# A change to a kernel

A Trainium2 kernel in raw Bass. Each change is traced through the code before it is run; then its result is given, and at the end why.

## The inputs

From the reference program:

~~~python
D_MODEL = 1024
BATCH = 1
SEQ = 256
DEPTH = 2
DEC_BATCH = 8
DEC_SEQ = 16
PAST_LEN = 256
CHUNK = 64
N_HEADS = 16
HEAD_DIM = D_MODEL // N_HEADS
D_FF = 2816
CONV_K = 31
N_A = DEPTH // 2
N_B = DEPTH - N_A
N_SUB = 3
ALPHA = float((2 * DEPTH) ** 0.25)
BETA = float((8 * DEPTH) ** -0.25)
Q_BLOCK = 128
LN_EPS = 1e-5
kernel_name = 'yoco_conformer_fox_stream_step'
_drawn_inputs = setup_inputs
def setup_inputs(seed: int = 0) -> dict:
    key = jax.random.key(seed)
    ks = jax.random.split(key, 40)
    n = lambda i, shape, s: jax.random.normal(ks[i], shape, jnp.float32) * s
    D = D_MODEL
    return {
        'x_prompt': n(0, (BATCH, SEQ, D), 1.0),
        'x_sample': n(1, (DEC_BATCH, DEC_SEQ, D), 1.0),
        'cache_conv': n(2, (N_A, DEC_BATCH, CONV_K - 1, D), 0.5),
        'cache_k': n(3, (DEC_BATCH, PAST_LEN, N_HEADS, HEAD_DIM), 1.0),
        'cache_v': n(4, (DEC_BATCH, PAST_LEN, N_HEADS, HEAD_DIM), BETA),
        'cache_logf': jax.nn.log_sigmoid(3.0 + n(5, (DEC_BATCH, PAST_LEN, N_HEADS), 1.0)),
        'c_prompt': n(6, (BATCH, D), 1.0),
        'c_sample': n(7, (DEC_BATCH, D), 1.0),
        'w_ada': n(8, (DEPTH, D, N_SUB * 3 * D), 0.1 * D ** -0.5),
        'b_ada': n(9, (DEPTH, N_SUB * 3 * D), 0.01),
        'ln_g': 1.0 + n(10, (DEPTH, N_SUB, D), 0.01),
        'ln_b': n(11, (DEPTH, N_SUB, D), 0.01),
        'ffn_w_gate': n(12, (DEPTH, 2, D, D_FF), D ** -0.5),
        'ffn_w_up': n(13, (DEPTH, 2, D, D_FF), D ** -0.5),
        'ffn_w_down': n(14, (DEPTH, 2, D_FF, D), BETA * D_FF ** -0.5),
        'pw1_w': n(15, (N_A, D, 2 * D), D ** -0.5),
        'pw1_b': n(16, (N_A, 2 * D), 0.01),
        'dw_w': n(17, (N_A, CONV_K, D), CONV_K ** -0.5),
        'dw_b': n(18, (N_A, D), 0.01),
        'conv_ln_g': 1.0 + n(19, (N_A, D), 0.01),
        'conv_ln_b': n(20, (N_A, D), 0.01),
        'pw2_w': n(21, (N_A, D, D), BETA * D ** -0.5),
        'pw2_b': n(22, (N_A, D), 0.01),
        'w_ada_kv': n(23, (D, 2 * D), 0.1 * D ** -0.5),
        'b_ada_kv': n(24, (2 * D,), 0.01),
        'w_k': n(25, (D, D), D ** -0.5),
        'w_v': n(26, (D, D), BETA * D ** -0.5),
        'w_f': n(27, (D, N_HEADS), D ** -0.5),
        'b_f': jnp.linspace(1.0, 6.0, N_HEADS, dtype=jnp.float32) + n(28, (N_HEADS,), 0.01),
        'w_q': n(29, (N_B, D, D), D ** -0.5),
        'w_o': n(30, (N_B, D, D), BETA * D ** -0.5),
    }
def setup_inputs(seed=0):
    import zlib
    import numpy as np
    out = dict(_drawn_inputs(seed))
    spreads = {}
    factors = {'cache_logf': 8.0,
     'b_ada': 3.721,
     'pw1_b': 5.351,
     'dw_b': 8.0,
     'conv_ln_g': 8.0,
     'conv_ln_b': 8.0,
     'pw2_b': 7.823,
     'b_ada_kv': 3.964}
    for name, (base, spread) in spreads.items():
        noise = np.random.default_rng([zlib.crc32(name.encode()), seed]).standard_normal(out[name].shape)
        drawn = base * np.exp(spread * noise) if base else spread * noise
        out[name] = __import__('jax').numpy.asarray(drawn.astype(out[name].dtype))
    for name, factor in factors.items():
        out[name] = (out[name] * factor).astype(out[name].dtype)
    return out
~~~

## The kernel

This version passes the check below. Parts that the changes do not touch are left out, as marked.

~~~python
from contextlib import ExitStack
import numpy as np
import concourse.bass as bass
from concourse import mybir
F32 = mybir.dt.float32
F32R = mybir.dt.float32r
ALU = mybir.AluOpType
ACT = mybir.ActivationFunctionType
AX = mybir.AxisListType
P = 128
D = 1024
KT = D // P
SEQ = 256
DB, DS = 8, 16
T = SEQ + DB * DS
FF = 2816
FT = FF // P
PAST = 256
# ... lines 19 to 25 stand in the diff
UR = UROW - 2
NG = 1 + DB
ALPHA = float(4 ** 0.25)
EPS = 1e-5
UNIT = 1024
RING = 4
NB32 = T // 32
DOWN_K = ((0, 8), (8, 7), (15, 7))
def down_parts(dd):
    return DOWN_K if dd == 0 else DOWN_K[::-1]
FFN_UNITS = 2 * FT + 3 * KT
NK = PAST + DS
NEG = -1e30
U_FFN0 = 0
U_PW1 = U_FFN0 + FFN_UNITS
U_PW2 = U_PW1 + 2 * KT
U_FFN1 = U_PW2 + KT
U_K = U_FFN1 + FFN_UNITS
U_V = U_K + KT
U_FFN2 = U_V + KT
# ... lines 46 to 65 left out
_par("dw_b", KT)
_par("dw_rest", REST * KT)
# ... lines 68 to 74 left out
NCUM, NCS = DB * NK + SEQ, DB * NK
# ... lines 76 to 97 left out
def build_program(nc, W, ADA0, ADA, par_d, con_d, x_d, c_d, conv_d, cw_d, kt_d, v_d, lf_d, wf_d,
                  y_o, kT_o, v_o, lf_o, conv_o, nc_d):
    with ExitStack() as ctx:
        place = [(nc.sbuf_base + 31) // 32 * 32]
        def at(name, shape, offset, dt=F32):
            return nc.alloc_sbuf_tensor_at(name, shape, dt, offset=offset)
        def sb(name, shape, dt=F32):
            n = int(np.prod(shape[1:])) * 4
            o = place[0]
            place[0] += (n + 31) // 32 * 32
            return at(name, shape, o, dt)
        def sem(name):
            return ctx.enter_context(nc.semaphore(name))
        xa = sb("xa", [P, KT, T])
        z = sb("z", [P, KT, T])
        hH = sb("hH", [P, KT, T], F32R)
        hL = sb("hL", [P, KT, T], F32R)
        raw = sb("raw", [P, RING, UNIT])
        wH = sb("wH", [P, RING, UNIT], F32R)
        wL = sb("wL", [P, RING, UNIT], F32R)
        araw = sb("araw", [P, 2, 2, 512])
        hid = place[0]
        hidH = sb("hidH", [P, FT, T], F32R)
        hidL = sb("hidL", [P, FT, T], F32R)
        BLK = KT * T * 4
# ... lines 123 to 130 stand in the diff
        conv_st = at("conv_st", [P, KT - 1, HIST * NG], o4)
        assert o4 + 4 * KT * DB * HIST <= hid + 3 * BLK and o4 + 4 * (KT - 1) * HIST * NG <= hid + 3 * BLK
        assert o4 + 56 * UW <= hid + 2 * FT * T * 4
        kvH = at("kvH", [P, KT, T], hid, F32R)
        kvL = at("kvL", [P, KT, T], hid + BLK, F32R)
        kv32 = at("kv32", [P, KT, T], hid + 2 * BLK)
        kF = at("kF", [P, KT, T], hid + 3 * BLK)
        vS = at("vS", [P, 3, D], hid + 4 * BLK)
        hH_off = hH.manual_sbuf_range[0]
        lfA = at("lfA", [H, NCUM], hH_off)
        lfS = lfA[:, 0:DB * NK].rearrange("h (b n) -> h b n", b=DB)
        lfP = lfA[:, DB * NK:NCUM]
        hL_off = hL.manual_sbuf_range[0]
        piece_at = {"raw": araw, "H": at("gapH", [P, 3, 2, 512], hH_off), "L": at("gapL", [P, 3, 2, 512], hL_off),
                    "Z": at("gapZ", [P, 2, 2, 512], z.manual_sbuf_range[0] + 4096),
                    "D": at("gapD", [P, 6, 2, 512], hid), "E": at("gapE", [P, 4, 2, 512], hid + 4 * BLK)}
        lf_l = at("lf_l", [H, T], hL_off)
        lf_m = at("lf_m", [H, T], hL_off + 4 * T)
        lf_e = at("lf_e", [H, T], hL_off + 8 * T)
        lf_g = at("lf_g", [H, T], hL_off + 12 * T)
        lf_n = at("lf_n", [H, T], hL_off + 16 * T)
        q32 = at("q32", [P, KT, T], hid)
        KA = at("KA", [P, KT, SEQ], hid + 12288)
        VA = at("VA", [P, 2, D], hid + 20480)
        qP = at("qP", [P, 2, 2, SEQ], hid + 28672)
        Kn = at("Kn", [P, KT, DB * DS], araw.manual_sbuf_range[0])
        KTb = at("KTb", [P, 2, KT, PAST], hid + 32768)
        Vb = at("Vb", [P, 2, 2, D], hid + 49152)
# ... lines 159 to 166 left out
        qbd = sb("qbd", [P, 2, KT, 2 * DS])
        u4_own = sb("u4_own", [P, UW])
        u4_low = at("u4_low", [P, UW], craw.manual_sbuf_range[0])
        assert craw.manual_sbuf_range[0] + 4 * UW <= u4_own.manual_sbuf_range[0]
# ... lines 171 to 180 left out
        epS = sb("epS", [P, 2, DB * DS])
        zs = sb("zs", [P, T])
        rstd = sb("rstd", [P, T])
        mS = sb("mS", [P, T])
        vC = sb("vC", [P, 3, NB32])
        cS = sb("cS", [P, T])
# ... lines 187 to 197 left out
        ncX, ncXL = at("ncX", [P, NCX], sqs.manual_sbuf_range[0]), at("ncXL", [P, NCX], rstd.manual_sbuf_range[0])
        ncXH = at("ncXH", [P, NCX], mS.manual_sbuf_range[0], F32R)
# ... lines 200 to 202 left out
        tapsT = at("tapsT", [P, QUADS, P], tmp.manual_sbuf_range[0])
        sg_off = sg.manual_sbuf_range[0]
        conv_end = at("conv_end", [P, HIST * NG], sg_off)
        prS = [at("prS0", [P, NK], sg_off), at("prS1", [P, 512], sg_off + 4 * NK), at("prS2", [P, NK], hid + 65536),
# ... lines 207 to 209 left out
        gap_c = [at(f"gapC{i}", [P, 2, 512], offset) for i, offset in enumerate(
            (tmp.manual_sbuf_range[0], hid + 4 * KT * UW, o4 + 32 * UW, o4 + 32 * UW + 4096))]
        assert tmp.manual_sbuf_range[0] + 4096 <= zs.manual_sbuf_range[0]
        z0R = at("z0R", [P, T], cS.manual_sbuf_range[0], F32R)
        wfR = at("wfR", [P, KT, 3, H], hid + 65536, F32R)
# ... lines 215 to 217 left out
        bank = [ctx.enter_context(nc.psum_tensor(f"bank{i}", [P, 512], F32)) for i in range(8)]
        MEAN, VAR, ADB = bank[6], bank[4], bank[7]
        def pcol(name, c=0, n=1):
            a = PAR[name][0]
            return par[:, bass.ds(a + c, n)]
        par_in, wf_in, con_in, c_in, convc_in, lf_in, conv_out = (sem(n) for n in (
            "par_in", "wf_in", "con_in", "c_in", "convc_in", "lf_in", "conv_out"))
        x_in = [sem(f"x_in{i}") for i in range(4)]
        quarter_in = [sem(f"quarter_in{i}") for i in range(4)]
        land_in = [sem(f"land_in{i}") for i in range(FIRST_CHUNKS)]
        w_in = [sem(f"w_in{i}") for i in range(RING)]
        w_hi = sem("w_hi")
        w_lo = sem("w_lo")
        w_used = sem("w_used")
        piece_in = {p: sem(f"{p}_in") for p in ("raw0", "raw1", "Z0", "Z1", *GAP_B, *GAP_C, *GAP_E, *GAP_F, "H0", "H1", "D0", "D1")}
        a0_mm, a0_tv, a0_mod = (sem(n) for n in ("a0_mm", "a0_tv", "a0_mod"))
        a_mm, a_tv, a_mod = (sem(n) for n in ("a_mm", "a_tv", "a_mod"))
        cact_ok, scaled_par, zeroed = sem("cact_ok"), sem("scaled_par"), sem("zeroed")
        z_ready = sem("z_ready")
        c_mm, cs_done, xc_done, xcp_done, y0_done, z0_round = (sem(n) for n in (
            "c_mm", "cs_done", "xc_done", "xcp_done", "y0_done", "z0_round"))
        sq_done, sqs_done, ys_done, mean_ok, var_ok = (sem(n) for n in (
            "sq_done", "sqs_done", "ys_done", "mean_ok", "var_ok"))
        ms_done, sd_done = sem("ms_done"), sem("sd_done")
        vr_done, zc_done, zn_done = (sem(n) for n in ("vr_done", "zc_done", "zn_done"))
        mt_done, moments_done, root_done = (sem(n) for n in ("mt_done", "moments_done", "root_done"))
        ab0_done, ab_done, hp_done, hs1_done, hs_done, hh_done, hl_done, xa_done = (sem(n) for n in (
            "ab0_done", "ab_done", "hp_done", "hs1_done", "hs_done", "hh_done", "hl_done", "xa_done"))
        sm_done = sem("sm_done")
        gm_done = sem("gm_done")
        ep1_done = sem("ep1_done")
        sg_done, prod, hidh, hidl = (sem(n) for n in ("sg_done", "prod", "hidh", "hidl"))
# ... lines 250 to 256 stand in the diff
        kv_out, nc_out, fin_out = sem("kv_out"), sem("nc_out"), sem("fin_out")
        nc_parts, conr_done, ncp_in, ncs_in, ncr_done, ncx_in, ncx_out = (sem(n) for n in (
            "nc_parts", "conr_done", "ncp_in", "ncs_in", "ncr_done", "ncx_in", "ncx_out"))
        q_done, qp_done, qbd_done, nc_zero = (sem(n) for n in ("q_done", "qp_done", "qbd_done", "nc_zero"))
        ka_in, va_in, kn_in = sem("ka_in"), sem("va_in"), sem("kn_in")
        sk_in, sv_in = ([sem(f"{n}{i}") for i in range(2)] for n in ("sk_in", "sv_in"))
        turn_mm, turned = sem("turn_mm"), sem("turned")
        s_mm, nm_done, p_done, ri_done, pn_done, t_mm, pt_done, pv_mm, pv_free = (sem(n) for n in (
            "s_mm", "nm_done", "p_done", "ri_done", "pn_done", "t_mm", "pt_done", "pv_mm", "pv_free"))
        y_done = sem("y_done")
        TAP_PLACE = ((0, 0), (1, 0), (0, 1), (1, 1), (0, 2), (2, 0), (0, 3), (1, 2))
        GATE_VEC = [V_L0 + 2, V_L0 + 5, V_L0 + 8, V_L1 + 2, V_L1 + 5, V_L1 + 8]
        MODS = [(-1, 0, V_L0, False), (0, 1, V_L0 + 3, False), (2, 2, V_L0 + 6, False),
                (3, 3, V_KV, True), (3, 3, V_L1, False), (4, 4, V_L1 + 3, False), (5, 5, V_L1 + 6, False)]
        LAST_MEANS, LAST_BANKS = 3, (0, 1, 2, 3, 7)
        VECTOR_STREAMS = 1
        FIRST_STREAMS = {0: 1, 2: 2, 3: 3, 4: 5, 5: 6}
        M_S0, M_S1, M_PW2, M_S2, M_KV, M_S3, M_S4, M_O, M_S5 = range(9)
        FFN_M = [M_S0, M_S2, M_S3, M_S5]
# ... lines 276 to 284 left out
        B_CONV, B_CONV_GAP, B_PW2_GAP, B_O_GAP = 9, (10, 11, 12), (13, 14, 15), (34, 35)
        def streams(ap):
            return ap.rearrange("p k (b t) -> p k b t", b=DB)
# ... lines 288 to 291 left out
        def window(ap, q):
            return (ap[:, q:q + SEQ],
                    ap[:, HIST + SEQ:UROW].rearrange("p (b t) -> p b t", b=DB)[:, :, q:q + DS])
        def sums_before(n):
            return sum(SUMMED[:n]) - 3 * n
        def tiles_before(n):
            return sums_before(n) + sum(m in ROUNDED for m in range(n))
        def over_tokens(ap, k):
            return ap.unsqueeze(3).to_broadcast([P, k, DB, DS])
        def piece_tile(place):
            if place in GAP_C:
                return gap_c[int(place[-1])][:]
            return piece_at[place[:-1]][:, int(place[-1])]
        def eaten(q):
            return 2 + q + 1
        def last_in(places, s):
            return eaten(max(4 * b + kq for b in s for kq in range(4) if PLACES[b][kq][0] in places))
        def shifted_tile(d, g):
            if d % 4 < 3:
                return u4[:, d % 4, g]
            return (u4_own[:], u4_tail[:, 0], u4_tail[:, 1], u4_low[:])[g]
        def shifted_rows(queue, d, t):
# ... lines 314 to 319 stand in the diff
        def load_taps(queue, d):
            queue.dma_start(tap_tile(d), cw_d[d].rearrange("p (q c) -> p q c", q=QUADS))\
                .then_inc(taps_in[TAP_PLACE[d][0]], 16)
        block = ctx.enter_context(nc.Block())
        @block.sync
        def _(sp):
            def w_unit(n, slot, wait=True):
                if wait:
                    sp.wait_ge(w_lo, n - (RING - 1))
                sp.dma_start(raw[:, slot, :], W[n]).then_inc(w_in[slot], 16)
            def w_units(n, count, wait=True):
                for j in range(count):
                    w_unit(n + j, j % RING, wait)
            def piece(s, kq):
                place, before = PLACES[s][kq], PIECE_USES[4 * s + kq][1]
                if before is not None and place in LOOP4:
                    sp.wait_ge(a_mm, eaten(before))
                sp.dma_start(piece_tile(place), ADA[4 * s + kq]).then_inc(piece_in[place], 16)
            def loop_piece(s, kq):
                sp.wait_ge(a_mm, 4 * s + kq - 1)
                sp.dma_start(piece_tile(LOOP4[kq]), ADA[4 * s + kq]).then_inc(piece_in[LOOP4[kq]], 16)
            def ffn(fi):
# ... lines 342 to 356 left out
                if n_up:
                    w_units(u + 2 * RING, RING)
                    for kq in range(4):
                        w_unit(u + 3 * RING + kq, kq)
                        if kq == 2:
                            mi, e = Z_FREE[fi]
                            sp.wait_ge(hp_done, KT * mi + KT)
                            sp.wait_ge(xa_done, KT * e + KT)
# ... lines 365 to 418 left out
            def conv_tile(d):
                sp.wait_ge(u_done, 2 + d + 1)
                if d > 3:
                    sp.wait_ge(cv_mm, d - 3)
                for t in range(2):
                    shifted_rows(sp, d, t)
                if 2 < d < KT - 1:
                    sp.wait_ge(cv_mm, d - 2)
# ... lines 427 to 430 left out
            piece(B_CONV, 0)
            piece(B_CONV, 1)
            for i in range(4):
# ... lines 434 to 437 left out
                if i == 2:
                    piece(B_CONV, 2)
                    piece(B_CONV, 3)
# ... lines 441 to 447 left out
            sp.wait_ge(cv_mm, KT - 2)
            piece(B_CONV_GAP[2], 0)
            sp.wait_ge(cv_mm, KT - 1)
# ... lines 451 to 453 left out
            sp.wait_ge(hist_ok, 4)
            sp.dma_start(conv_o[:, 0:KT - 1], conv_st[:]).then_inc(conv_out, 16)
            sp.dma_start(conv_o[:, KT - 1], conv_end[:]).then_inc(conv_out, 16)
# ... lines 457 to 484 left out
            def new_v(b):
                sp.dma_start(Vn[P - DS:P, b % 2], v_o[SEQ + DS * b:SEQ + DS * b + DS, :]).then_inc(sv_in[b % 2], 16)
# ... lines 487 to 506 left out
            for b in range(2, DB + 1):
                if b < DB:
# ... lines 509 to 528 left out
        def _(pool):
            g = nc.gpsimd
            def center(n, q):
                pool.wait_ge(cs_done, n + 1)
                if q == 2:
                    pool.wait_ge(xa_done, KT * (n + (n == 0)))
                if q == 0:
                    g.tensor_tensor(z[:, 0, :], z[:, 0, :], cS[:], ALU.subtract).then_inc(y0_done, 1)
                else:
                    ks = slice(2 * q, 2 * q + 2)
                    g.tensor_tensor(xa[:, ks, :], xa[:, ks, :], cS[:].unsqueeze(1).to_broadcast([P, 2, T]),
                                    ALU.subtract).then_inc(xcp_done, 1)
            def add_tile(n, k):
                pool.wait_ge(z_ready, 2 + KT * n + k + 1)
# ... lines 543 to 585 left out
            def residual(e):
                for k in range(KT):
                    c, first = e * KT + k, 0
                    if e == 1:
                        first = SEQ
                        g.tensor_scalar(xa[:, k, 0:SEQ], z[:, k, 0:SEQ], gA[:, c:c + 1], bP[:, k:k + 1],
                                        ALU.mult, ALU.add)
                    g.tensor_scalar(xa[:, k, first:T], z[:, k, first:T], gA[:, c:c + 1], bA[:, c:c + 1],
                                    ALU.mult, ALU.add).then_inc(xa_done, 1)
            modulate(0)
            pool.wait_ge(scaled_par, 1)
            residual(0)
            sums(0)
            modulate(1)
            pool.wait_ge(convc_in, 16)
            g.memset(uF[:, :, 0:HIST], 0.0).then_inc(hist_ok, 1)
            g.memset(uF[:, :, UROW:UW], 0.0).then_inc(hist_ok, 1)
            for k in range(KT):
                op = g.tensor_copy(uF[:, k, HIST + SEQ:UROW].rearrange("p (b t) -> p b t", b=DB)[:, :, 0:HIST],
                                   conv_in[:, k])
# ... lines 606 to 625 stand in the diff
            sums(3)
            modulate(3)
            pool.wait_ge(f_mm, 1)
            pool.wait_ge(hl_done, 8 * M_KV + 8)
            modulate(4)
            residual(3)
            sums(4)
            modulate(5)
            residual(4)
            def block_q(b):
                for hh in range(2):
                    rows = slice(HD * hh, HD * hh + HD)
                    g.tensor_copy(qbd[rows, b % 2, :, DS * hh:DS * hh + DS],
                                  q32[rows, :, SEQ + DS * b:SEQ + DS * b + DS]).then_inc(qbd_done, 1)
                    pool.wait_ge(qbd_done, 2 * b + hh + 1)
            def pair_q(i):
                for hh in range(2):
                    rows = slice(HD * hh, HD * hh + HD)
                    g.tensor_copy(qP[rows, i % 2, hh, :], q32[rows, i, 0:SEQ]).then_inc(qp_done, 1)
# ... lines 645 to 649 left out
            pool.wait_ge(xa_done, 5 * KT)
# ... lines 651 to 667 left out
        def _(act):
            a = nc.scalar
            def refill(n, slot):
                act.wait_ge(w_used, n - (RING - 1))
                act.wait_ge(w_in[slot], landed(n, slot))
                a.activation(wH[:, slot, :], raw[:, slot, :], ACT.Copy).then_inc(w_hi, 1)
            def first_quarter(p):
                cols = slice(256 * p, 256 * p + 256)
                act.wait_ge(quarter_in[p], 16)
                a.activation(wH[:, :, cols], raw[:, :, cols], ACT.Copy).then_inc(w_hi, 1)
            def landed(n, slot):
                return 4 * n - 4 * slot
            def shift(n):
                if n in ROUNDED:
                    act.wait_ge(z_ready, 2 + KT * n + 1)
                    a.activation(z0R[:], z[:, 0, :], ACT.Copy).then_inc(z0_round, 1)
                act.wait_ge(c_mm, n + 1)
                a.activation(cS[:], MEAN[:, 0:T], ACT.Copy, scale=float(KT)).then_inc(cs_done, 1)
            def square(n, k):
                if k == 0:
                    act.wait_ge(y0_done, n + 1)
                else:
                    act.wait_ge(z_ready, 2 + KT * n + k + 1)
# ... lines 691 to 695 left out
            def mean_square(n, following=None):
                act.wait_ge(mt_done, n + 1)
                a.activation(mS[:], MEAN[:, 0:T], ACT.Copy).then_inc(ms_done, 1)
                if n == 6:
                    a.activation(cS[:], MEAN[:, 0:T], ACT.Copy, scale=-1.0).then_inc(ms_done, 1)
# ... lines 701 to 704 left out
            def split_h(m, mi, src, dst):
# ... lines 706 to 709 left out
                for k0, nk in PARTS:
# ... lines 711 to 727 left out
                    a.activation(dst[:, k0:k0 + nk, :], src[:, k0:k0 + nk, :], ACT.Copy).then_inc(hh_done, nk)
            def ffn(fi):
                u = FFN_U[fi]
                def gate_up(i):
                    for j in range(2):
# ... lines 733 to 739 left out
                        a.activation(hidH[:, f, :], tmp[:, j, :], ACT.Copy).then_inc(hidh, 1)
                n_ln = FFN_LN[fi]
                gate_up(0)
                if fi == 0:
                    act.wait_ge(con_in, 32)
                    a.activation(conR[:, 0:P], ident, ACT.Copy)
                    a.activation(conR[:, P:N_ROUND], conS[:], ACT.Copy)
                    a.activation(conR[:, N_ROUND:N_ROUND + 1], con[:, C_ONES:C_ONES + 1], ACT.Copy)\
# ... lines 748 to 751 left out
                for dd in range(KT):
# ... lines 753 to 758 left out
                    if dd == 0:
                        shift(n_ln)
# ... lines 761 to 769 left out
            split_h(M_S1, 1, h32, hH)
            act.wait_ge(hl_done, 8 * M_S1 + 8)
            for d in range(KT):
                j, n = d % 2, U_PW1 + 2 * d
                if d == 4:
                    shift(1)
                refill(n + RING, 2 * j)
                act.wait_ge(w_used, n + 2)
                act.wait_ge(u_done, d + 1)
                a.activation(sg[:, j, :], bank[2 * j + 1][:, 0:T], ACT.Sigmoid,
                             bias=pcol("pw1_b", KT + d)).then_inc(sig_done, 1)
                refill(n + RING + 1, 2 * j + 1)
                act.wait_ge(u_done, 2 + d + 1)
                if d > 3:
                    act.wait_ge(cv_mm, d - 3)
                shifted_rows(act, d, 2)
                if d == KT - 1:
                    act.wait_ge(cv_mm, KT - 3)
                    load_taps(act, KT - 2)
                shifted_rows(act, d, 3)
# ... lines 790 to 795 stand in the diff
            a.preload_act_table(ACT.Sqrt)
            mean_square(1, ACT.Silu)
            act.wait_ge(a_mm, last_in("H", B_CONV_GAP))
            for k0, nk in PARTS:
                act.wait_ge(zn_done, KT * 1 + k0 + nk)
                for k in range(k0, k0 + nk):
                    a.activation(h32[:, k, :], z[:, k, :], ACT.Silu, bias=pcol("cln_b", k),
                                 scale=pcol("cln_g", k)).then_inc(silu_done, 1)
                act.wait_ge(silu_done, k0 + nk)
                a.activation(hH[:, k0:k0 + nk, :], h32[:, k0:k0 + nk, :], ACT.Copy).then_inc(hh_done, nk)
            def projected(u, n_ln):
                for d in range(KT):
                    if d > 1:
                        square(n_ln, d - 1)
                    if d == KT - 1:
                        a.preload_act_table(ACT.Sqrt)
                    refill(u + RING + d, d % RING)
                    if d == 1:
                        shift(n_ln)
                        square(n_ln, 0)
# ... lines 816 to 823 left out
            a.activation(wfR[:, :, 0:2, :], wf[:].unsqueeze(2).to_broadcast([P, KT, 2, H]), ACT.Copy).then_inc(gate_parts, 1)
            for i in range(2):
                if i == 1:
                    act.wait_ge(f_mm, 1)
                    a.activation(lf_t[:], bank[6][2 * H:3 * H, 0:T], ACT.Copy).then_inc(gate_parts, 1)
# ... lines 829 to 833 left out
                for j in range(RING):
                    n = U_K + RING * i + j
                    act.wait_ge(w_used, n + 1)
                    a.activation(kF[:, RING * i + j, :], bank[j][:, 0:T], ACT.Copy).then_inc(kf_done, 1)
# ... lines 838 to 840 left out
            for half in range(2):
# ... lines 842 to 844 left out
                for t in range(3):
                    a.activation(vS[:, t, half * 512:(half + 1) * 512], bank[4 * half + t][:, :], ACT.Copy)\
                        .then_inc(vs_done, 1)
            act.wait_ge(ncx_in, 16)
            a.activation(ncXH[:], ncX[:], ACT.Copy).then_inc(nc_parts, 1)
# ... lines 850 to 852 left out
            def query(k):
                act.wait_ge(w_used, U_Q + k + 1)
                a.activation(q32[:, k, :], bank[k if k < RING else 7 - k % 2][:, 0:T], ACT.Copy, scale=HD ** -0.5)                    .then_inc(q_done, 1)
# ... lines 856 to 866 left out
            def evac_t(n):
                kind, _ = JOBS[n]
                for half in range(2):
                    w = 2 * width(kind, half) if kind == "p" else 3 * P
                    act.wait_ge(t_mm, 2 * n + half + 1)
                    a.activation(PT[:, half, 0:w], bank[4 + half][:, 0:w], ACT.Copy).then_inc(pt_done, 1)
# ... lines 873 to 876 left out
            a.activation(ncA[:, NCS:], ncR[:, NCS:], ACT.Copy).then_inc(ncr_done, 1)
            query(RING)
            query(RING + 1)
            for n in range(NJ + 1):
# ... lines 881 to 884 left out
                if n == 0:
# ... lines 886 to 888 left out
                    a.activation(ncA[:, 0:NCS], ncR[:, 0:NCS], ACT.Copy).then_inc(ncr_done, 1)
                if 0 <= n - 4 < RING:
                    refill(U_O + n - 4, n - 4)
            act.wait_ge(turned, DB)
            for k0, nk in PARTS:
                if k0 == 4:
                    act.wait_ge(pv_free, NJ)
                a.activation(hH[:, k0:k0 + nk, :], z[:, k0:k0 + nk, :], ACT.Copy).then_inc(hh_done, nk)
# ... lines 897 to 899 left out
            for k in range(KT):
                c = 6 * KT + k
                act.wait_ge(zn_done, KT * 6 + k + 1)
                op = a.activation(z[:, k, :], z[:, k, :], ACT.Identity, bias=pcol("ln_b", c), scale=pcol("ln_g", c))
# ... lines 904 to 906 left out
        def _(dve):
# ... lines 908 to 913 left out
            def refill(n, slot):
                dve.wait_ge(w_hi, n + 1)
                v.tensor_tensor(wL[:, slot, :], raw[:, slot, :], wH[:, slot, :].bitcast(F32), ALU.subtract)\
                    .then_inc(w_lo, 1)
            def modulation(s, bank=ADB):
                dve.wait_ge(a_mm, 4 * s + 6)
                dve.wait_ge(a_mod, s + 1)
                v.transpose(adaT[:].rearrange("p m c -> p (m c)"), bank[:, 0:P]).then_inc(a_tv, 1)
                dve.wait_ge(a_tv, s + 2)
                k = 2 * FIRST_CHUNKS + 4 * s
                v.tensor_tensor(mods[:, bass.ds(k, 4), :], adaT[:, :, 0:NG],
                                pcol("b_ada", k, 4).unsqueeze(2).to_broadcast([P, 4, NG]), ALU.add).then_inc(a_mod, 1)
            def first_modulation(p):
# ... lines 927 to 933 left out
                v.tensor_tensor(mods[:, k:k + 2, :], adaT[:, 0:2, 0:NG],
                                pcol("b_ada", k, 2).unsqueeze(2).to_broadcast([P, 2, NG]), ALU.add).then_inc(a0_mod, 1)
            def center(n, k0, nk):
                dve.wait_ge(cs_done, n + 1)
                v.tensor_tensor(xa[:, k0:k0 + nk, :], xa[:, k0:k0 + nk, :],
                                cS[:].unsqueeze(1).to_broadcast([P, nk, T]), ALU.subtract).then_inc(xc_done, 1)
            def normalise(n, h=None, gap=(), second=bank[5]):
                def mean_out(k0, nk):
                    ks = slice(k0, k0 + nk)
                    v.tensor_tensor(z[:, ks, :], z[:, ks, :],
                                    mS[:].unsqueeze(1).to_broadcast([P, nk, T]), ALU.subtract)\
                        .then_inc(zc_done, nk)
                def scaled(k0, nk):
                    ks = slice(k0, k0 + nk)
                    dve.wait_ge(zc_done, KT * n + k0 + nk)
                    v.tensor_tensor(z[:, ks, :], z[:, ks, :],
                                    rstd[:].unsqueeze(1).to_broadcast([P, nk, T]), ALU.mult).then_inc(zn_done, nk)
# ... lines 951 to 957 left out
                v.tensor_tensor(vC[:, 1], vT[:, :, 0], vC[:, 0], ALU.subtract).then_inc(vr_done, 1)
# ... lines 959 to 963 left out
                v.transpose(rstd[:].rearrange("p (b c) -> p b c", c=32),
# ... lines 965 to 986 left out
                else:
                    mean_out(2, 1)
                    scaled(2, 1)
                    for k in range(LAST_MEANS, KT):
                        dve.wait_ge(c_mm, 7 + k - LAST_MEANS + 1)
                        v.tensor_tensor(z[:, k, :], bank[LAST_BANKS[k - LAST_MEANS]][:, 0:T], rstd[:], ALU.mult)\
                            .then_inc(zn_done, 1)
                for s, out in zip(gap, (ADB, second, MEAN)):
                    modulation(s, out)
# ... lines 996 to 1004 left out
            def prepare_first(pair):
# ... lines 1006 to 1009 left out
                shift, scale = mods[:, 2 * pair:2 * pair + 2, :], mods[:, KT + 2 * pair:KT + 2 * pair + 2, :]
                gg = pcol("ln_g", 2 * pair, 2).unsqueeze(2).to_broadcast([P, 2, NG])
                bb = pcol("ln_b", 2 * pair, 2).unsqueeze(2).to_broadcast([P, 2, NG])
                step(v.scalar_tensor_tensor(Am[:, 0, ks], scale, 1.0, gg, ALU.add, ALU.mult))
                step(v.scalar_tensor_tensor(Bm[:, 0, ks], scale, 1.0, bb, ALU.add, ALU.mult))
                v.tensor_tensor(Bm[:, 0, ks], Bm[:, 0, ks], shift, ALU.add).then_inc(ab0_done, 1)
            def prepare(mi):
                _, e, vec, _ = MODS[mi]
                dve.wait_ge(a_mod, 1 + 2 * (vec + 2) - FIRST_CHUNKS // 2)
                shift, scale = mods[:, KT * vec:KT * vec + KT, :], mods[:, KT * vec + KT:KT * vec + 2 * KT, :]
                gg = pcol("ln_g", e * KT, KT).unsqueeze(2).to_broadcast([P, KT, NG])
                bb = pcol("ln_b", e * KT, KT).unsqueeze(2).to_broadcast([P, KT, NG])
                step(v.scalar_tensor_tensor(Am[:, mi % 2], scale, 1.0, gg, ALU.add, ALU.mult))
                step(v.scalar_tensor_tensor(Bm[:, mi % 2], scale, 1.0, bb, ALU.add, ALU.mult))
                v.tensor_tensor(Bm[:, mi % 2], Bm[:, mi % 2], shift, ALU.add).then_inc(ab_done, 1)
# ... lines 1025 to 1029 left out
            def rest(m, src, hi, lo, k0, nk):
                ks = slice(k0, k0 + nk)
                dve.wait_ge(hh_done, KT * m + k0 + nk)
                v.tensor_tensor(lo[:, ks, :], src[:, ks, :], hi[:, ks, :].bitcast(F32), ALU.subtract)\
# ... lines 1034 to 1043 left out
            def add_residual(r, d, src, par2, bias=None):
# ... lines 1045 to 1051 left out
                if bias is None:
                    v.tensor_tensor(epS[:, par2].rearrange("p (b t) -> p b t", b=DB),
                                    src[:, SEQ:T].rearrange("p (b t) -> p b t", b=DB),
                                    G[:, d, 1:NG].unsqueeze(2).to_broadcast([P, DB, DS]), ALU.mult)\
                        .then_inc(ep1_done, 1)
                else:
                    v.scalar_tensor_tensor(epS[:, par2].rearrange("p (b t) -> p b t", b=DB),
                                           src[:, SEQ:T].rearrange("p (b t) -> p b t", b=DB), bias,
                                           G[:, d, 1:NG].unsqueeze(2).to_broadcast([P, DB, DS]),
                                           ALU.add, ALU.mult).then_inc(ep1_done, 1)
                dve.wait_ge(ep1_done, KT * r + d + 1)
                v.tensor_tensor(z[:, d, SEQ:T], epS[:, par2], xa[:, d, SEQ:T], ALU.add).then_inc(z_ready, 1)
            def ffn(fi):
                u, (s, n_up, n_down) = FFN_U[fi], FFN_ADA[fi]
                r, n_ln = FFN_SUB[fi], FFN_LN[fi]
                def gate_up(i):
                    for j in range(2):
# ... lines 1069 to 1076 left out
                        v.tensor_tensor(hidL[:, f, :], tmp[:, j, :], hidH[:, f, :].bitcast(F32), ALU.subtract)\
                            .then_inc(hidl, 1)
                gate_up(0)
                if n_up:
                    with dve.Fori(0, n_up) as i:
                        gate_up(2 * i + 1)
                        gate_up(2 * i + 2)
                        modulation(s + i)
# ... lines 1085 to 1088 left out
                dve.wait_ge(xa_done, KT * (r + 1))
                for dd in range(KT):
# ... lines 1091 to 1097 left out
                    if dd in (2, 4) and dd // 2 <= n_down:
                        modulation(s + n_up + dd // 2 - 1)
# ... lines 1100 to 1114 left out
            dve.sem_inc(z_ready, 2)
            dve.sem_inc(u_done, 2)
# ... lines 1117 to 1119 left out
            g0, b0 = PAR["ln_g"][0], PAR["ln_b"][0]
            v.tensor_scalar(gA[:], par[:, g0:g0 + 7 * KT], ALPHA, None, ALU.mult)
            v.tensor_scalar(bA[:], par[:, b0:b0 + 7 * KT], ALPHA, None, ALU.mult).then_inc(scaled_par, 1)
            def first_quarter(p):
                cols = slice(256 * p, 256 * p + 256)
                dve.wait_ge(w_hi, p + 1)
                v.tensor_tensor(wL[:, :, cols], raw[:, :, cols], wH[:, :, cols].bitcast(F32), ALU.subtract)\
                    .then_inc(w_lo, 1)
            for pair in range(4):
                if pair == 3:
                    first_quarter(3)
                prepare_first(pair)
                if pair < 3:
                    first_quarter(pair)
                rest(M_S0, h32, hH, hL, 2 * pair, 1)
                rest(M_S0, h32, hH, hL, 2 * pair + 1, 1)
            ffn(0)
            gate(1)
            step(v.tensor_tensor(bP[:], pcol("pw2_b", 0, KT), Gm[:, 1, :, 0], ALU.mult))
# ... lines 1139 to 1156 stand in the diff
                        else:
                            dve.wait_ge(rest_done, 2 * REST * d + 2 * q + part - 1)
                            op = v.scalar_tensor_tensor(acc[part], src, w, acc[part], ALU.mult, ALU.add)
# ... lines 1160 to 1173 stand in the diff
                v.scalar_tensor_tensor(uP, A[:, 0:SEQ], pcol("pw1_b", d), sg[:, j, 0:SEQ], ALU.add, ALU.mult)
                v.scalar_tensor_tensor(uS, A[:, SEQ:T].rearrange("p (b t) -> p b t", b=DB),
                                       pcol("pw1_b", d), sg[:, j, SEQ:T].rearrange("p (b t) -> p b t", b=DB),
                                       ALU.add, ALU.mult).then_inc(u_done, 1)
                refill(n + RING, 2 * j)
# ... lines 1179 to 1190 stand in the diff
                if r > 1:
                    gate(r)
                for mi in PREP[r]:
                    prepare(mi)
                dve.wait_ge(xa_done, KT * (r + 1))
                for d in range(KT):
                    if d == 1:
                        center(n_ln, 1, 1)
                    dve.wait_ge(w_used, u + d + 1)
                    add_residual(r, d, bank[d % RING], d % 2, bias=pcol("pw2_b", d) if with_bias else None)
                    refill(u + RING + d, d % RING)
                    if d in (1, 3, 5):
                        center(n_ln, d + 1, 2)
                normalise(n_ln, NEXT_H[r], gap)
            projected(U_PW2, 1, 2, True, B_PW2_GAP)
            ffn(1)
            dve.wait_ge(gate_parts, 1)
            v.tensor_tensor(wfR[:, :, 2, :], wf[:], wfR[:, :, 0, :].bitcast(F32), ALU.subtract).then_inc(gate_parts, 1)
            for n in range(U_K + RING, U_K + 2 * RING):
# ... lines 1210 to 1217 left out
            step(v.tensor_tensor(lf_n[:], lf_m[:], lf_g[:], ALU.subtract))
# ... lines 1219 to 1221 left out
            step(v.tensor_copy(lfS[:, :, PAST:NK], lf_n[:, SEQ:T].rearrange("h (b t) -> h b t", b=DB)))
            one_row = pcol("ln_g", 0)[0:H, :]
            for b in range(DB):
                v.tensor_tensor_scan(lfS[:, b], one_row.to_broadcast([H, NK]), lfS[:, b], 0.0,
                                     ALU.mult, ALU.subtract).then_inc(ncum_done, 1)
            v.tensor_tensor_scan(lfP, one_row.to_broadcast([H, SEQ]), lf_n[:, 0:SEQ], 0.0,
                                 ALU.mult, ALU.subtract).then_inc(ncum_done, 1)
# ... lines 1229 to 1234 left out
            v.tensor_tensor(ncXL[:], ncX[:], ncXH[:].bitcast(F32), ALU.subtract).then_inc(nc_parts, 1)
# ... lines 1236 to 1270 left out
            def half_refill(n, slot, half):
                cols = slice(512 * half, 512 * half + 512)
                dve.wait_ge(w_hi, n + 1)
                op = v.tensor_tensor(wL[:, slot, cols], raw[:, slot, cols], wH[:, slot, cols].bitcast(F32),
                                     ALU.subtract)
                if half:
                    op.then_inc(w_lo, 1)
            def out_stream(n):
                _, b = JOBS[n]
                dve.wait_ge(turn_mm, b + 1)
                for hh in range(2):
                    rows = slice(HD * hh, HD * hh + HD)
                    src = bank[7][rows, 0:2 * P].rearrange("p (k c) -> p k c", k=KT)
                    op = v.tensor_copy(z[rows, :, SEQ + DS * b:SEQ + DS * b + DS], src[:, :, DS * hh:DS * hh + DS])
# ... lines 1285 to 1291 left out
            dve.wait_ge(xa_done, 5 * KT)
# ... lines 1293 to 1309 left out
        def _(pe):
# ... lines 1311 to 1368 left out
            def shift(n):
# ... lines 1370 to 1375 left out
                else:
                    pe.wait_ge(z_ready, 2 + KT * n + 1)
                    mm(MEAN[:, 0:T], ones, z[:, 0, :], start=True, stop=True).then_inc(c_mm, 1)
            def stats(n, gap=(), second=bank[5]):
# ... lines 1380 to 1383 left out
                for k in range(SUMMED[n] - 1, KT - 1):
                    pe.wait_ge(z_ready, 2 + KT * n + k + 1)
# ... lines 1386 to 1388 left out
                pe.wait_ge(z_ready, 2 + KT * (n + 1))
# ... lines 1390 to 1394 left out
            def ffn(fi):
# ... lines 1396 to 1415 left out
                for dd in range(KT):
                    pe.wait_ge(z_ready, KT * FFN_LN[fi] + dd + 1)
                    for j, (k0, nk) in enumerate(down_parts(dd)):
# ... lines 1419 to 1425 left out
                        if j == 0 and dd == 1:
                            shift(FFN_LN[fi])
# ... lines 1428 to 1466 left out
            def taps(d):
# ... lines 1468 to 1472 left out
                pe.wait_ge(z_ready, 2 + KT + d - 1)
                for part in range(2):
                    for q in range(QUADS):
                        for g in range(4):
                            rows = slice(32 * g, 32 * g + 32)
                            src = window(shifted_tile(d, g), 4 * q)[part]
                            acc = out[rows, 0:SEQ] if part == 0 else \
                                out[rows, SEQ:T].rearrange("p (b t) -> p b t", b=DB)
                            op = mm(acc, weights[:, q, rows], src, start=q == 0, stop=q == QUADS - 1)
                op.then_inc(cv_mm, 1)
            for d in range(KT):
# ... lines 1484 to 1486 left out
                elif d > 1:
                    pe.wait_ge(u_done, d + 1)
                    unit(n, 2 * j, bank[2 * j][:, 0:T], hH, hL)
                    if d == 4:
                        shift(1)
                    unit(n + 1, 2 * j + 1, bank[2 * j + 1][:, 0:T], hH, hL)
                if d in (4, 6):
                    body_piece(B_CONV, d - 4)
                    body_piece(B_CONV, d - 3)
# ... lines 1496 to 1500 left out
            pe.wait_ge(u_done, 2 + KT)
            stats(1, B_CONV_GAP, bank[3])
            pe.wait_ge(u_done, 2 + KT)
            def projected(u, n_ln, m, gap, together):
                lead(u, hH, hL, m, units=together)
                for d in range(together, KT):
                    if d == max(2, together):
                        shift(n_ln)
                    if d >= RING:
                        pe.wait_ge(z_ready, 2 + KT * n_ln + d - RING + 1)
# ... lines 1511 to 1546 left out
            def scores(n):
# ... lines 1548 to 1562 left out
                for half in range(2):
# ... lines 1564 to 1573 left out
                    else:
                        mm(S[:, 0:NK], conR[:, R_SELH + P * half:R_SELH + P * half + P], ncA[:, NK * i:NK * i + NK],
                           start=True, stop=False)
                        mm(S[:, PAST:NK], conR[:, 0:P], conR[:, R_MS:R_MS + DS], start=False, stop=False)
            def stream_scores(n):
                _, i = JOBS[n]
                s = i % 2
                for half in range(2):
# ... lines 1582 to 1585 left out
                    for kk in range(4):
                        op = mm(S[32 * kk:32 * kk + 32, PAST:NK], qbd[:, s, 4 * half + kk, :],
                                Kn[:, 4 * half + kk, DS * i:DS * i + DS], start=False, stop=True)
# ... lines 1589 to 1656 left out
            def last_mean(k):
                mm(bank[LAST_BANKS[k - LAST_MEANS]][:, 0:T], ident, cS[:], start=False, stop=True).then_inc(c_mm, 1)
# ... lines 1659 to 1695 left out
def _tap_blocks(w):
    taps = np.zeros((4 * QUADS, D), np.float32)
    taps[:] = w[:4 * QUADS]
    cw = np.zeros((KT, 4, 32, QUADS, 4, 32), np.float32)
    c = np.arange(32)
    cw[:, :, c, :, :, c] = taps.reshape(QUADS, 4, KT, 4, 32).transpose(4, 2, 1, 0, 3)
    return cw.reshape(KT, P, QUADS * P)
def _constants():
# ... lines 1704 to 1708 left out
    for hf in range(2):
        con[8 * hf + r // DS, C_SELH + P * hf + r] = 1.0
        con[H + 8 * hf + r // DS, C_SELH + P * hf + r] = 1.0
    con[:, C_MP:C_MP + P] = np.where(r[None, :] <= r[:, None], 0.0, NEG)
    con[:, C_MS:C_MS + DS] = np.where(np.arange(DS)[None, :] <= (r % DS)[:, None], 0.0, NEG)
    return con
def kernel(**inputs):
# ... lines 1716 to 1730 left out
    put("dw_b", _cols(i["dw_b"]))
    put("dw_rest", np.concatenate([_cols(i["dw_w"][0][4 * QUADS + q]) for q in range(REST)], 1))
# ... lines 1733 to 1737 left out
    x = np.concatenate([i["x_prompt"].reshape(SEQ, D), i["x_sample"].reshape(DB * DS, D)], 0)
# ... lines 1739 to 1742 left out
    arrays = {
# ... lines 1744 to 1746 left out
        "conv_d": fm(i["cache_conv"][0].reshape(DB * HIST, D)).reshape(P, KT, DB, HIST),
        "cw_d": _tap_blocks(i["dw_w"][0]),
        "kt_d": np.ascontiguousarray(
            i["cache_k"].reshape(DB, PAST, KT, P).transpose(0, 3, 2, 1)),
        "v_d": i["cache_v"].reshape(DB, PAST, D),
# ... lines 1752 to 1754 left out
    outs = {"y_o": (P, KT, T), "kT_o": (P, KT, T), "v_o": (T, D), "lf_o": (H, T), "conv_o": (P, KT, HIST * NG)}
# ... lines 1756 to 1764 left out
    return (y[:SEQ].reshape(1, SEQ, D), y[SEQ:].reshape(DB, DS, D),
            cv[:HIST].reshape(1, 1, HIST, D),
            k[:SEQ].reshape(1, SEQ, H, HD), v[:SEQ].reshape(1, SEQ, H, HD), lf[:SEQ].reshape(1, SEQ, H),
            cv[HIST:].reshape(1, DB, HIST, D),
            k[SEQ:].reshape(DB, DS, H, HD), v[SEQ:].reshape(DB, DS, H, HD), lf[SEQ:].reshape(DB, DS, H))
~~~

## The check

Each version is built for the chip and then run in the instruction-level simulator with its race detector on. The run must end, and the outputs must be finite and agree with the reference within bounds. A version can fail by a data race, a semaphore race, a deadlock, NaN or inf, wrong values, a read of memory that it has not written, or a refusal by the build. The simulator fills memory that was never written with NaN and refuses most reads of bytes that still belong to an earlier tile.

## Change 1, to the kernel above

~~~diff
--- before.py
+++ after.py
@@ -19,7 +19,7 @@
 H, HD = 16, 64
 CK = 31
 HIST = CK - 1
-QUADS = CK // 4
+QUADS = 6
 REST = CK - 4 * QUADS
 UROW = HIST + SEQ + DB * (HIST + DS)
 UW = UROW + 2
@@ -123,8 +123,8 @@
         land = at("land", [P, FIRST_CHUNKS, 2, 4, 256], hid)
         h32 = at("h32", [P, KT, T], hid + 3 * BLK)
         uF = at("uF", [P, KT, UW], hid)
-        taps4 = at("taps4", [P, 2, QUADS + 1, P], hid + 4 * KT * UW)
-        o4 = hid + 4 * KT * UW + 8 * (QUADS + 1) * P
+        taps4 = at("taps4", [P, 2, QUADS + 2, P], hid + 4 * KT * UW)
+        o4 = hid + 4 * KT * UW + 8 * (QUADS + 2) * P
         conv_in = at("conv_in", [P, KT, DB, HIST], o4)
         u4 = at("u4", [P, 3, 4, UW], o4)
         u4_tail = at("u4_tail", [P, 2, UW], o4 + 48 * UW)
@@ -250,7 +250,7 @@
         hist_ok, sig_done, u_done, cv_mm = (sem(n) for n in ("hist_ok", "sig_done", "u_done", "cv_mm"))
         taps_in = [sem(f"taps_in{i}") for i in range(3)]
         u4_in = [sem(f"u4_in{i}") for i in range(4)]
-        silu_done, rest_done = sem("silu_done"), sem("rest_done")
+        silu_done, rest_done, taps_moved = sem("silu_done"), sem("rest_done"), sem("taps_moved")
         kf_done, vs_done, f_mm, lf_chain, ncum_done, lfo_done = (sem(n) for n in (
             "kf_done", "vs_done", "f_mm", "lf_chain", "ncum_done", "lfo_done"))
         gate_parts = sem("gate_parts")
@@ -314,6 +314,8 @@
             for g in range(4):
                 queue.dma_start(shifted_tile(d, g)[32 * t:32 * t + 32, 0:UR], uF[32 * g:32 * g + 32, d, t:t + UR])\
                     .then_inc(u4_in[d % 4], 16)
+        def two_parts(ap):
+            return ap[:, 0:SEQ], ap[:, SEQ:T].rearrange("p (b t) -> p b t", b=DB)
         def tap_tile(d):
             s = TAP_PLACE[d][0]
             return tapsT[:] if s == 2 else taps4[:, s, 0:QUADS]
@@ -606,20 +608,17 @@
             op.then_inc(hist_ok, 1)
             pool.wait_ge(scaled_par, 2)
             residual(1)
+            def shift_taps(d):
+                pool.wait_ge(cs_done, 2)
+                pool.wait_ge(rest_done, 2 * REST * (d + 1))
+                g.tensor_tensor(z[:, d, :], z[:, d, :], cS[:], ALU.subtract).then_inc(taps_moved, 1)
             center(1, 0)
+            shift_taps(1)
             for k in range(1, KT - 1):
+                if k == 1:
+                    shift_taps(2)
                 add_tile(1, k)
                 add_square(1, k)
-                if k == 4:
-                    pool.wait_ge(u_done, 2 + KT)
-                    pool.wait_ge(cv_mm, k + 1)
-                    for d in range(KT):
-                        to = conv_st[:, d] if d < KT - 1 else conv_end[:]
-                        g.tensor_copy(to[:, 0:HIST], uF[:, d, SEQ:SEQ + HIST])
-                        op = g.tensor_copy(
-                            to[:, HIST:].rearrange("p (b t) -> p b t", b=DB),
-                            uF[:, d, HIST + SEQ:UROW].rearrange("p (b t) -> p b t", b=DB)[:, :, DS:DS + HIST])
-                    op.then_inc(hist_ok, 1)
             sums(2)
             modulate(2)
             residual(2)
@@ -790,6 +789,14 @@
                 if d > 3:
                     square(1, d - 4)
             square(1, KT - 4)
+            act.wait_ge(cv_mm, KT - 3)
+            for k in range(KT):
+                to = conv_st[:, k] if k < KT - 1 else conv_end[:]
+                a.activation(to[:, 0:HIST], uF[:, k, SEQ:SEQ + HIST], ACT.Copy)
+                op = a.activation(to[:, HIST:].rearrange("p (b t) -> p b t", b=DB),
+                                  uF[:, k, HIST + SEQ:UROW].rearrange("p (b t) -> p b t", b=DB)[:, :, DS:DS + HIST],
+                                  ACT.Copy)
+            op.then_inc(hist_ok, 1)
             square(1, KT - 3)
             square(1, KT - 2)
             square(1, KT - 1)
@@ -1139,18 +1146,16 @@
             v.tensor_tensor(bP[:], bP[:], bA[:, KT:2 * KT], ALU.add).then_inc(scaled_par, 1)
             dve.wait_ge(hist_ok, 3)
             def rest_taps(d):
-                total = (rstd, mS)[d % 2]
-                acc = (total[:, 0:SEQ], total[:, SEQ:T].rearrange("p (b t) -> p b t", b=DB))
-                shift = (cS[:, 0:SEQ], cS[:, SEQ:T].rearrange("p (b t) -> p b t", b=DB))
-                if d > 0:
+                acc, shift = two_parts(z[:, d]), two_parts(cS[:])
+                dve.wait_ge(xa_done, KT + d + 1)
+                dve.wait_ge(u_done, 2 + d + 1)
+                if d > 2:
                     dve.wait_ge(cs_done, 2)
-                if d > 1:
-                    dve.wait_ge(z_ready, 2 + KT + d - 1)
                 for q in range(REST):
                     w = pcol("dw_rest", KT * q + d)
                     for part in range(2):
                         src = window(uF[:, d], 4 * QUADS + q)[part]
-                        if q == 0 and d == 0:
+                        if q == 0 and d < 3:
                             op = v.tensor_scalar(acc[part], src, w, None, ALU.mult)
                         elif q == 0:
                             op = v.scalar_tensor_tensor(acc[part], src, w, shift[part], ALU.mult, ALU.subtract)
@@ -1160,14 +1165,15 @@
                         op.then_inc(rest_done, 1)
             def conv_out_tile(d):
                 dve.wait_ge(cv_mm, d + 1)
-                dve.wait_ge(xa_done, KT + d + 1)
-                dve.wait_ge(rest_done, 2 * REST * (d + 1))
-                v.scalar_tensor_tensor(z[:, d, :], bank[4 + d % 2][:, 0:T], pcol("dw_b", d), (rstd, mS)[d % 2][:],
+                if 0 < d < 3:
+                    dve.wait_ge(taps_moved, d)
+                else:
+                    dve.wait_ge(rest_done, 2 * REST * (d + 1))
+                v.scalar_tensor_tensor(z[:, d, :], bank[4 + d % 2][:, 0:T], pcol("dw_b", d), z[:, d, :],
                                        ALU.add, ALU.add).then_inc(z_ready, 1)
+            TAPS_AT = {1: 0, 3: 1, 4: 2, 5: 3, 6: 4, 7: 5}
             for d in range(KT):
                 j, n = d % 2, U_PW1 + 2 * d
-                if d > 2:
-                    rest_taps(d - 3)
                 dve.wait_ge(sig_done, d + 1)
                 A = bank[2 * j]
                 uP, uS = window(uF[:, d], HIST)
@@ -1179,12 +1185,13 @@
                 refill(n + RING + 1, 2 * j + 1)
                 if d > 2:
                     conv_out_tile(d - 3)
-            rest_taps(KT - 3)
+                if d in TAPS_AT:
+                    rest_taps(TAPS_AT[d])
+            rest_taps(KT - 2)
             conv_out_tile(KT - 3)
-            rest_taps(KT - 2)
+            rest_taps(KT - 1)
+            modulation(B_CONV)
             conv_out_tile(KT - 2)
-            modulation(B_CONV)
-            rest_taps(KT - 1)
             conv_out_tile(KT - 1)
             normalise(1, (M_PW2, h32, hH, hL), B_CONV_GAP, bank[3])
             def projected(u, r, n_ln, with_bias, gap):
~~~

### Trace

1. The diff, hunk by hunk.
   - `QUADS` goes 7 to 6, so `REST` goes 3 to 7. This touches `dw_rest`, `tapsT`, `cw_d`, the PE `taps` loop and `rest_done` counts.
   - `taps4` and `o4` use `QUADS + 2`.
   - A new semaphore `taps_moved` and a helper `two_parts` appear.
   - Pool gains `shift_taps(1)` and `shift_taps(2)` on `z` and `cS`, and loses the history copies with their `u_done` and `cv_mm` waits.
   - ACT gains those copies (`uF` to `conv_st`/`conv_end`, `hist_ok`).
   - On DVE, `rest_taps` accumulates in `z[:, d]` instead of `rstd`/`mS`, tiles 0 to 2 skip the shift, and the order changes through `TAPS_AT`.
   - In the tail, `modulation(B_CONV)` moves before `conv_out_tile(KT - 2)`.

2. Sizes. `taps4` was 7+1 = 8 blocks per slot and is 6+2 = 8, so the pitch is still 4096 bytes. UW = 30+256+8*46+2 = 656. Then `o4` = hid + 20992 + 8192 = hid + 29184, unchanged. `tap_tile` takes `0:QUADS`, six blocks, matching the `q=QUADS` view of `cw_d`. `tapsT` shrinks to 3072 bytes. `par` grows by 4*8*4 = 128 bytes; the full SBUF total cannot be formed from the printed lines.

3. Do the taps still cover 31? PE takes `4 * q` plus t for q 0..5, so taps 0..23; the weights are `w[:4 * QUADS]`. DVE takes `4 * QUADS + q` for q 0..6, so 24..30. Host data for `dw_rest` loops over `REST`. The largest window ends at 30+256 = 286 for the prompt and 30+16 = 46 within a stream row, both in range. All 31 taps appear once.

4. Is `z[:, d]` free when `rest_taps` first writes it? Tile 0 is written at d=1, earlier than before. It waits `xa_done` >= 8+0+1, raised by the second Pool instruction of `residual(1)` for that tile, and each Q7 core takes its own partitions in order. The other readers of old `z` produce the pw1 input. `u_done` >= 3 follows a pw1 product that contracts over all of `hH`/`hL`, hence after every tile was modulated. Both lines stand at the head of `rest_taps`. Nothing old is read late.

5. Could an ADA piece in place Z lie there? `gapZ` covers z+4096 to z+12288, tiles 2 to 7. `PLACES` is left out. B_CONV pieces 2 and 3 are consumed by PE at d=6, while the old code already wrote tiles 2 at d=5 and 3 at d=6, and `z` is live until `residual(1)`. The printed lines show no piece there, and tile 2 moves only from d=5 to d=4.

6. Accumulation chain. The wait is `2 * REST * d + 2 * q + part - 1`. For d=0, q=1, part=0 it asks for 1, the q=0 part 0 operation. For d=3, q=6, part=1 it asks for 42+12+0 = 54; the q=5 part 1 operation is number 42+12 = 54. For d=7, q=6, part=1 it is 98+12 = 110, likewise exact. Thus each same-engine read of a just-written result has its semaphore; the Trainium skill's VectorE page says that its DRAIN is no fence.

7. Shift arithmetic. Formerly tiles 1..7 had `cS` subtracted at q=0, and tile 0 in `center(1, 0)`. Now tiles 3..7 keep that, with `cs_done` >= 2, and tiles 1 and 2 get it on Pool. `shift_taps(1)` waits `rest_done` >= 28, `shift_taps(2)` >= 42: precisely the ends of tiles 1 and 2. `conv_out_tile(1)` waits `taps_moved` 1 and `conv_out_tile(2)` waits 2. Tile 0 waits `rest_done` 14 and is centred later. Each tile is shifted exactly once, with both hand-overs ordered.

8. Does this cross-wait close a cycle? Run it.
   - d=1: DVE does taps 0, needing Pool's `residual(1)`, which needs only `scaled_par` 2 raised before the loop.
   - d=3: `conv_out_tile(0)` raises `z_ready` to 11; then taps 1, giving 28.
   - d=4: PE's `shift(1)` and ACT's `shift(1)` need `z_ready` 11 and give `cs_done` 2. Pool runs `center(1, 0)` and `shift_taps(1)`, giving `taps_moved` 1. DVE passes `conv_out_tile(1)`, then does taps 2, giving 42.
   - Pool then runs `shift_taps(2)` before `add_tile(1, 1)`, and waits only on 42.
   - d=5: `conv_out_tile(2)` passes, then taps 3.
   - d=7: `conv_out_tile(4)`, taps 5.
   - ACT's `square(1, 0)` at d=4 needs `y0_done` 2, which precedes `shift_taps(1)` on Pool.
   
   PE's `taps(d)` needs conv-out of tile d-2, whose schedule is unchanged. No cycle forms.

9. Tail. Taps 6, conv-out 5, taps 7, modulation, conv-out 6 and 7. `modulation(B_CONV)` waits `a_mm` >= 42. PE's last `body_piece(B_CONV, 3)` stands at d=6, before it needs conv-out 6. PE's `taps(7)` needs `z_ready` 16, conv-out 5, already issued before the modulation. The moved line blocks nobody.

10. The history copies on ACT: are the targets free? `conv_st` is 7*270*4 = 7560 bytes at `o4`, inside `u4` slot 0 (10496 bytes), used by tiles 0 and 4. `cv_mm` >= 5 covers `taps(4)`. It ends at hid + 36744, below `h32` at hid + 36864. `conv_end` takes 1080 bytes of `sg[:, 0]`, last read by DVE for tile 6. The removed Pool wait `u_done` 2+KT seems missing; however, ACT's own loop at d=7 executes `act.wait_ge(u_done, 2 + d + 1)`, value 10, before reaching here. That covers both `uF` of all tiles and `sg`.

11. `hist_ok`: Pool raises it to 3, DVE waits 3 before any `u_done` of the loop, and ACT's raise follows `u_done` 10. So the DVE wait cannot be met by ACT's increment, and the queue's wait for 4 needs all four. The increment sits on the last ACTIVATE; ACT's queue is strict FIFO in the Trainium skill, and the operand kinds (SBUF fp32, partition plus two free dimensions) are ordinary.

12. Does anything on Pool lean on the removed waits? `add_tile` has its own `z_ready`; the lines of `add_square` are left out. Of the squares, the ACT copies delay only 5 to 7, and they wait on nothing that those feed. `cS` is next written by ACT for sublayer 2, after all of `z_ready` for this one, hence after `taps_moved` 2. `rstd` and `mS` merely lose writers.

13. Legality of `conv_out_tile`: one PSUM input, one SBUF tensor input, and in-place output at the same elements. `shift_taps` is SBUF only, as Pool needs.

14. Weighing: no fault was found. The riskiest new access is the accumulation in `z[:, 1]` and `z[:, 2]` shared by DVE and Pool, closed by `pool.wait_ge(rest_done, 2 * REST * (d + 1))` and `dve.wait_ge(taps_moved, d)`. The remaining doubt is 128 bytes of space and the unseen places. The forecast is a pass.

Verdict before the run: it passes the check (chance of passing: 88 in 100).

### Result

The version passed the check.

## Why change 1 passed

A near version failed with a data race:

~~~text
RaceCondition: Single-core race (core 0)
WRITE(gapC1_139) without proper synchronization with prior op WRITE(taps4_62) that updates taps_in1 to 48, but this WRITE only waited on taps_in1 >= 32. Both are SDMA packets (numbered per (queue, engine) ring, over the whole run, in the order their producers registered them): prior is packets on HWDGE queue of SP (qSPDynamicHW) engines 0,1,2,3,4,5,6,7,8,9,10,11,12,13,14,15 (#216 on engine 0); current is packets on HWDGE queue of SP (qSPDynamicHW) engines 0,1,2,3,4,5,6,7,8,9,10,11,12,13,14,15 (#234 on engine 0): same ring (engine 0), but no packet from #216 up to (not including) #234 carries D [cut]
[cut]
~~~

From that version to this one:

~~~diff
--- before.py
+++ after.py
@@ -124,6 +124,6 @@
         h32 = at("h32", [P, KT, T], hid + 3 * BLK)
         uF = at("uF", [P, KT, UW], hid)
-        taps4 = at("taps4", [P, 2, QUADS + 1, P], hid + 4 * KT * UW)
-        o4 = hid + 4 * KT * UW + 8 * (QUADS + 1) * P
+        taps4 = at("taps4", [P, 2, QUADS + 2, P], hid + 4 * KT * UW)
+        o4 = hid + 4 * KT * UW + 8 * (QUADS + 2) * P
         conv_in = at("conv_in", [P, KT, DB, HIST], o4)
         u4 = at("u4", [P, 3, 4, UW], o4)
~~~

The most fragile place is the `taps4` slot pitch. `gap_c` puts `gapC1` at `hid + 4 * KT * UW`, the start of `taps4`, with shape `[P, 2, 512]`, which is 4096 bytes. With `QUADS = 6`, `QUADS + 2` keeps the pitch at 8 * 128 * 4 = 4096 bytes, so `gapC1` covers slot 0 exactly and slot 1 begins where it ends. Each tile loads only `0:QUADS`, 3072 bytes.

The near version kept `QUADS + 1`, a pitch of 3584. Slot 1 then spans 3584 to 6656 in use, and bytes 3584 to 4095 are also `gapC1`'s. In `TAP_PLACE`, slot 1 serves tiles 1, 3 and 7, so `taps_in1` at 48 is tile 7's load. The message names that write, and a `gapC1` write that had waited only for 32. The value 32 is tile 3's load, the last slot 1 load that PE needs before it finishes tile 6; a wait for tile 6's product would thus free slot 0, whose last user is tile 6, but would not cover tile 7's taps in slot 1. The exact wait before the `gapC1` piece is likely one of the printed `cv_mm` waits on SP; its place is left out.

The rule comes from the message and the DMA page: sharing a queue does not order a DMA's write after an earlier DMA's write; a wait on a completion semaphore does. The longer pitch removes the overlap with slot 1, so no order between tile 7's load and the `gapC1` write is needed.

On a chip. No chip run of this version is shown, and a pass in the simulator leaves that open.

The trace in hindsight. The forecast was right. Step 2 came nearest: it recounted the pitch as 4096 bytes and `o4` as unchanged. It never set `gapC1`, 4096 bytes from the same address, against slot 1, so the fault that `QUADS + 2` prevents was not named; step 14 ranked the `z` accumulation as riskiest instead. Steps 5 and 12 rested partly on left-out lines (`PLACES`, `add_square`), and step 2 left the space total open. The pass settles the build's space doubt and, for the simulator, the hand-over by `taps_moved`.

To carry over. When a constant that sizes a buffer's slots changes, check every other tensor placed by address over that buffer, and compare its byte length with the new slot pitch, because its waits may guard one slot only.
